# A change to a kernel

A Trainium2 kernel in raw Bass. Each change is traced through the code before it is run; then its result is given, and at the end why.

## The inputs

From the reference program:

~~~python
D_MODEL = 1024
BATCH = 1
SEQ = 256
DEPTH = 2
CONV_WIDTH = 512
CONV_K = 3
SSM_WIDTH = 512
SSM_GROUP = 16
SSM_GROUPS = SSM_WIDTH // SSM_GROUP
SSM_STATE = 64
DT_MIN = 0.001
DT_MAX = 0.1
ATTN_HEADS = 8
HEAD_DIM = 64
ATTN_WIDTH = ATTN_HEADS * HEAD_DIM
IDX_HEADS = 4
IDX_DIM = 64
TOPK_MAX = 256
Q_BLOCK = 128
ROPE_THETA = 10000.0
N_BRANCH = 3
D_FF_DENSE = 2816
N_EXPERTS = 8
TOP_K_EXPERTS = 2
D_FF_EXPERT = 3584
N_DENSE_LAYERS = (DEPTH + 1) // 2
N_MOE_LAYERS = DEPTH // 2
EPS = 1e-6
IN_SIZES = (CONV_WIDTH, CONV_WIDTH, CONV_WIDTH, SSM_WIDTH, ATTN_WIDTH, HEAD_DIM, HEAD_DIM,
            IDX_HEADS * IDX_DIM, IDX_DIM, IDX_HEADS, N_BRANCH * D_MODEL)
IN_COLS = sum(IN_SIZES)
kernel_name = "hybrid_conv_s5_dsa_moe_block"
~~~

The reference program's inputs, by name, type and shape:

~~~text
x: float32 [1, 256, 1024]
ln1_g: float32 [2, 1024]
w_in: float32 [2, 1024, 6084]
conv_w: float32 [2, 3, 512]
ssm_lam_re: float32 [2, 32, 64]
ssm_lam_im: float32 [2, 32, 64]
ssm_log_dt: float32 [2, 32]
ssm_b_re: float32 [2, 32, 64, 16]
ssm_b_im: float32 [2, 32, 64, 16]
ssm_c_re: float32 [2, 32, 16, 64]
ssm_c_im: float32 [2, 32, 16, 64]
ssm_d: float32 [2, 512]
ssm_w_glu: float32 [2, 512, 512]
q_norm_g: float32 [2, 64]
k_norm_g: float32 [2, 64]
w_out_a: float32 [2, 512, 1024]
w_out_b: float32 [2, 512, 1024]
w_out_c: float32 [2, 512, 1024]
w_o: float32 [2, 1024, 1024]
ln2_g: float32 [2, 1024]
ffn_w1: float32 [1, 1024, 2816]
ffn_w3: float32 [1, 1024, 2816]
ffn_w2: float32 [1, 2816, 1024]
router_w: float32 [1, 1024, 8]
moe_w1: float32 [1, 8, 1024, 3584]
moe_w3: float32 [1, 8, 1024, 3584]
moe_w2: float32 [1, 8, 3584, 1024]
~~~

## The kernel

This version passes the check below. Parts that the changes do not touch are left out, as marked.

~~~python
from contextlib import ExitStack
import numpy as np
import concourse.bass as bass
from concourse import mybir
ALU = mybir.AluOpType
ACT = mybir.ActivationFunctionType
F32 = mybir.dt.float32
F32R = mybir.dt.float32r
I32 = mybir.dt.int32
AX_X = mybir.AxisListType.X
P = 128
D = 1024
SEQ = 256
BLOCKS = SEQ // P
DEPTH = 2
KD = D // P
# ... lines 17 to 19 left out
GROUP = 16
STATE = 64
SCHUNKS = (SSM // GROUP) * STATE // P
# ... lines 23 to 27 left out
EXPERTS = 8
FF_EXPERT = 3584
EPS = 1e-6
SLOTS = 96
ROUNDS = -(-SEQ // SLOTS)
TILE = 32
TILES = SLOTS // TILE
NEG = -1e30
# ... lines 36 to 41 stand in the diff
RAW = 6
SPLIT = 3
# ... lines 44 to 53 stand in the diff
C_KV, C_Q, C_SU, C_AU, C_AC, C_AB, C_GA, C_OA, C_GC, C_OC, C_GB, C_GB2, C_GLU, C_GB3, C_OB, C_WO = (
    0, 2, 4, 6, 8, 10, 12, 16, 18, 22, 24, 26, 27, 28, 29, 31)
# ... lines 56 to 73 left out
def mixer_stream(w_in, w_out_a, w_out_b, w_out_c, w_glu, w_o, layer):
    wi = w_in[layer].rearrange("(k p) n -> p k n", p=P)
    stripe = lambda col, width: [(wi[:, 4 * h:4 * h + 4, col:col + width], (4, width)) for h in range(2)]
    rows = lambda w: [(w.rearrange("(k p) n -> p k n", p=P)[:, 2 * h:2 * h + 2, :], (2, D))
# ... lines 78 to 89 left out
    def step(self, ins):
        ins.then_inc(self.sem, 1)
        self.n += 1
    def join(self):
        self.eng.wait_ge(self.sem, self.n)
    def then(self, ins):
        self.step(ins)
        self.join()
def trunk(nc, x, gains, w_in, par, w_glu, w_out_a, w_out_b, w_out_c, w_o, rope, slot_ids, ffn_w1, ffn_w3, ffn_w2,
          router_w, moe_w1, moe_w3, moe_w2, table_store, out):
    with ExitStack() as ctx:
        def sb(name, shape, dt=F32, scope=ctx):
            return scope.enter_context(nc.sbuf_tensor(name, shape, dt))
        def sem(name):
            return ctx.enter_context(nc.semaphore(name))
        ps = ctx.enter_context(nc.psum_tensor("ps", [P, 8, HALF], F32))
        raw = sb("raw", [P, RAW, CHUNK])
# ... lines 107 to 115 left out
        ident = sb("ident", [P, P])
        ones = sb("ones", [P, P])
# ... lines 118 to 157 left out
        row_ofs = (row_of, keybias[0:SCHUNKS, :, :].rearrange("p b k -> p (b k)"))
# ... lines 159 to 168 stand in the diff
        with ExitStack() as dense_end:
            hid2_hi = sb("hid2_hi", [P, HALF], F32R, dense_end)
            sb("dense_gap", [P, 3 * HALF], F32, dense_end)
# ... lines 172 to 178 stand in the diff
        y_lo = sb("y_lo", [P, D], F32R, ffn)[0:SLOTS]
        router_sb = sb("router_sb", [P, KD, EXPERTS], F32, ffn)
        sel_r = sb("sel_r", [P, BLOCKS, EXPERTS], F32R, ffn)
        channel_gain = sb("channel_gain", [P, KD], F32, ffn)
        upper_r = sb("upper_r", [P, P], F32R, ffn)
        ones_r = sb("ones_r", [P, P], F32R, ffn)
        slot_id = sb("slot_id", [P, 2, P], F32, ffn)
        pick = sb("pick", [P, BLOCKS, P], F32, ffn)[:, :, 0:SLOTS]
        pickT = sb("pickT", [P, BLOCKS, P], F32R, ffn)[0:SLOTS]
# ... lines 188 to 193 left out
        most = sb("most", [P, 1], F32, ffn)
        most_i = sb("most_i", [1, 1], I32, ffn)
        token_of = sb("token_of", [P, 1], I32, ffn)
        token_id = sb("token_id", [P, BLOCKS], F32, ffn)
# ... lines 198 to 204 left out
        last_hidT = xgT_all[:, KD:2 * KD, :].rearrange("p k n -> p (k n)")[:, 0:WIDE]
        raw_full = [sem(f"raw_full{i}") for i in range(RAW)]
        hi_done, lo_done, used = sem("hi_done"), sem("lo_done"), sem("used")
# ... lines 208 to 226 left out
        S = {n: sem(n) for n in names}
# ... lines 228 to 232 left out
        def acc_before(rnd, e):
            return 1 + 2 * BLOCKS if rnd == 0 else ACC_FIRST + 4 * (EXPERTS * (rnd - 1) + e)
        def scattered_before(rnd, e):
# ... lines 236 to 241 stand in the diff
            k, w = shape
            return buf[:, n % (RAW if buf is raw else SPLIT), 0:k * w].rearrange("p (k n) -> p k n", k=k)
        def split_hi(act, n, turns=0, width=CHUNK):
            act.wait_ge(raw_full[n % RAW], 16 * (n // RAW + 1) + 16 * turns)
            if n >= NATIVE + SPLIT - 1:
                act.wait_ge(used, n - SPLIT + 1 + 6 * turns)
            act.activation(w_hi[:, n % SPLIT, 0:width], raw[:, n % RAW, 0:width], ACT.Copy)\
               .then_inc(hi_done, NATIVE + 1 if n == NATIVE else 1)
        def split_lo(dve, n, seen=None, width=CHUNK):
            dve.wait_ge(hi_done, n + 1 if seen is None else seen)
# ... lines 252 to 254 left out
        def value(eng, v):
            return v if isinstance(v, int) else eng.snap(v)
# ... lines 257 to 356 left out
        def s5_powers(eng, own, first=0, last=7):
# ... lines 358 to 371 left out
            for level in range(first, last):
# ... lines 373 to 390 left out
                last = eng.tensor_tensor(dst[:, 1, n:2 * n, :], by_re[:, 1], by_im[:, 0], ALU.add)
# ... lines 392 to 442 left out
        def state_at(q):
# ... lines 444 to 448 left out
            else:
                at = size * (q if q in (2, 3) else q - 4)
# ... lines 451 to 456 left out
        def flat(t):
            return t.rearrange("p a b -> p (a b)")
# ... lines 459 to 470 left out
        def _(sp):
            for b in range(BLOCKS):
                sp.dma_start(x_tok[:, b, :], x[0][b * P:(b + 1) * P, :]).then_inc(S[f"x_loaded{b}"], 16)
            def load(n, src, dst):
                if n >= RAW:
                    sp.wait_ge(used if n - RAW < NATIVE else lo_done, n - RAW + 1)
# ... lines 477 to 485 left out
            def load_at(n, turns, src, read=lo_done):
                free = value(sp, n - RAW + 1 + 6 * turns)
                sp.wait_ge(read, free)
                shape = tuple(src.shape[1:])
                sp.dma_start(slot_view(raw, n, shape), src).then_inc(raw_full[n % RAW], 16)
            def dense():
# ... lines 492 to 494 left out
                with sp.Fori(0, (DENSE_STRIPES - 1) // 2) as t:
                    for h in range(2):
                        m = n + 2 + 3 * h
                        col = sp.snap((2 * t + 1 + h) * DENSE_W)
                        row = sp.snap((2 * t + h) * 2)
# ... lines 500 to 503 left out
                load(last, w2d[:, 2 * (DENSE_STRIPES - 1):2 * DENSE_STRIPES, :], slot_view(raw, last, (2, D)))
            w1e = moe_w1[0].rearrange("e (k p) n -> p (e k) n", p=P)
            w3e = moe_w3[0].rearrange("e (k p) n -> p (e k) n", p=P)
            w2e = moe_w2[0].rearrange("e (k p) n -> p (e k) n", p=P)
            K2 = FF_EXPERT // P
# ... lines 509 to 537 stand in the diff
            mixer(0)
# ... lines 539 to 543 left out
            with sp.If(most_tokens > SLOTS):
                for rnd in range(1, ROUNDS):
                    experts(rnd)
                sp.wait_ge(S["acc_done"], acc_before(ROUNDS, 0))
            for i in range(4):
                half, b = i // 2, i % 2
                cols = slice(half * HALF, (half + 1) * HALF)
                sp.wait_ge(S["acc_done"], acc_before(0, EXPERTS - 1) + i + 1)
# ... lines 552 to 555 left out
        def _(pe):
# ... lines 557 to 561 left out
            def whole_columns(n, bank, k0, width, first, last, blocks=range(BLOCKS)):
# ... lines 563 to 568 left out
                if BLOCKS - 1 in blocks:
                    mm.then_inc(used, 1)
            def whole_channels(n, bank, k0, first, last):
# ... lines 572 to 578 left out
                mm.then_inc(used, 1)
            def columns(n, bank, k0, nk, width, first, last, seen=None):
                pe.wait_ge(lo_done, n + 1 if seen is None else seen)
# ... lines 582 to 587 left out
                mm.then_inc(used, 1)
            def channels(n, bank, k0, x_hi, x_lo, first, last):
# ... lines 590 to 600 left out
                mm.then_inc(used, 1)
# ... lines 602 to 836 left out
                def stripe(c, bank, half, width=HALF):
                    if c0 + c + half < NATIVE:
                        whole_columns(c0 + c + half, bank, 4 * half, width, half == 0, half == 1)
                        return
                    columns(c0 + c + half, bank, 4 * half, 4, width, half == 0, half == 1)
# ... lines 842 to 1014 left out
            def dense():
                n0 = DENSE0
                def up(n, i, turns, parts=(0, 1)):
                    for which in parts:
                        bank, read = ((0, S["sil_done"]), (1, S["hid_done"]))[which]
                        if i is not None:
                            pe.wait_ge(read, i)
                        pe.wait_ge(lo_done, n + which + 1 + 6 * turns)
                        hi, lo = (slot_view(w, n + which, (KD, DENSE_W)) for w in (w_hi, w_lo))
                        for k in range(KD):
                            for c in range(DENSE_W // P):
                                dst = ps[:, bank, c * SEQ:(c + 1) * SEQ]
                                cols = slice(c * P, (c + 1) * P)
                                pe.matmul(dst, hi[:, k, cols], hT_hi[:, k, :], start=k == 0 and c == 0, stop=False,
                                          skip_group_check=True)
                                pe.matmul(dst, lo[:, k, cols], hT_hi[:, k, :], start=False, stop=False,
                                          skip_group_check=True)
                                mm = pe.matmul(dst, hi[:, k, cols], hT_lo[:, k, :], start=False, stop=k == KD - 1,
                                               skip_group_check=True)
                        mm.then_inc(used, 1)
# ... lines 1035 to 1037 left out
                def first_up():
# ... lines 1039 to 1041 left out
                    pe.wait_ge(lo_done, n0 + 1)
# ... lines 1043 to 1055 left out
                    mm.then_inc(used, 1)
# ... lines 1057 to 1062 left out
                pairs = (DENSE_STRIPES - 1) // 2
                def stripe(t, h, spread=False):
                    m = n0 + 2 + 3 * h
                    i = 2 * t + 1 + h
                    up(m, i, t)
                    if spread:
                        spread_a(1)
                    pe.wait_ge(S["hidT_lo_done"], i)
                    rows(m + 2, 0, x_hi, x_lo, False, False, bank=4, seen=m + 3 + 6 * t)
# ... lines 1072 to 1077 left out
                pe.wait_ge(S["hidT_lo_done"], DENSE_STRIPES - 1)
                two_rows(n0 + DENSE_CHUNKS - 2, ((x_hi, x_lo, 0), (last_hi, last_lo, 0)), 4, S["x_parts"],
                         DENSE_STRIPES)
            def route():
                def logits_of(b):
                    dst = ps[:, 0, b * EXPERTS:(b + 1) * EXPERTS]
                    for k in range(KD):
# ... lines 1085 to 1087 left out
                        mm = pe.matmul(dst, y_back[:, b, 0, tok], router_sb[:, k, :], start=b == 0 and k == 0,
                                       stop=k == KD - 1, skip_group_check=True)
# ... lines 1090 to 1092 left out
                        pe.matmul(ps[:, 3, :], hT_hi[:, 0, 0:P], hT_hi[:, 0:2, :].rearrange("p k t -> p (k t)"),
                                  start=True, stop=True, skip_group_check=True)
# ... lines 1095 to 1112 stand in the diff
                n0 = MOE0 + rnd * EXPERTS * MOE_CHUNKS
                e0 = rnd * EXPERTS
                i0 = DENSE_STRIPES + e0 * MOE_STRIPES
                def loaded(m, turns):
                    pe.wait_ge(raw_full[m % RAW], 16 * (m // RAW + 1) + 16 * turns)
                def four_tiles(bank, x_of, w, first, last, wide=WIDE):
                    rest = HALF - wide
                    for g in range(TILES):
                        pe.matmul(ps[tile_rows(g), bank, 0:wide], x_of(g), w[:, 0:wide], start=first, stop=last,
                                  skip_group_check=True, tile_position=(0, TILE * g))
                    for g in range(TILES):
                        mm = pe.matmul(ps[SLOTS:P, bank, g * rest:(g + 1) * rest], x_of(g), w[:, wide:HALF],
                                       start=first and g == 0, stop=last, skip_group_check=True,
                                       tile_position=(0, SLOTS))
                    return mm
# ... lines 1128 to 1163 stand in the diff
                        for chunk in range(2):
                            m = n + chunk
# ... lines 1166 to 1172 stand in the diff
                                mm.then_inc(used, 1)
                        if half == 0:
                            mm.then_inc(S["y_half"], 1)
                def gather(e):
                    pe.wait_ge(S["pick_done"], BLOCKS * (e0 + e + 1))
                    if rnd == 0:
                        pe.wait_ge(S["h_rows_made"], BLOCKS)
                    for k in range(KD):
                        for b in range(BLOCKS):
                            mm = pe.matmul(ps[:, 6 + k // 4, (k % 4) * P:(k % 4) * P + SLOTS],
                                           h_all[:, b, k * P:k * P + P], pick[:, b, :],
                                           start=k % 4 == 0 and b == 0, stop=b == 1, skip_group_check=True)
                        if k % 4 == 3:
                            mm.then_inc(S["gather_ps"], 1)
                def find_tokens(e):
# ... lines 1188 to 1194 stand in the diff
                    pe.wait_ge(S["xg_loaded"], 16 * (e0 + e))
                    for k in range(KD):
                        tr = pe.transpose(ps[:, 6 + k // 4, (k % 4) * P:(k % 4) * P + SLOTS],
                                          xg_tok[:, k * P:k * P + P], ident[0:SLOTS, 0:SLOTS])
                        if k % 4 == 3:
# ... lines 1200 to 1206 stand in the diff
                    pe.wait_ge(S["pickT_done"], scattered + 1)
# ... lines 1208 to 1214 stand in the diff
                                           stop=True, skip_group_check=True)
# ... lines 1216 to 1265 stand in the diff
                gather(0)
# ... lines 1267 to 1274 stand in the diff
                else:
                    with pe.Fori(0, EXPERTS - 1) as e:
# ... lines 1277 to 1292 left out
        def _(act):
# ... lines 1294 to 1316 left out
            def turned_hi(i, b, ready, bank, done, halves=(0, 1)):
                for half in halves:
                    act.wait_ge(ready, 4 * i + 2 * b + half + 1)
                    act.activation(turned_of(hT_hi, b, half), turned_ps(bank, b, half), ACT.Copy).then_inc(done, 1)
# ... lines 1321 to 1325 left out
            def sigmoid_gate(layer, c, k, half):
                act.wait_ge(used, MIX0[layer] + c + 2)
# ... lines 1328 to 1582 left out
            def silu(i, after, width=HALF):
                act.wait_ge(used, after)
                act.wait_ge(S["hid_done"], i)
                act.activation(sil[:, 0:width], ps[:, 0, 0:width], ACT.Silu).then_inc(S["sil_done"], 1)
            def dense():
                n = DENSE0
                def made_hi(i, rows_used):
                    act.wait_ge(S["hid_done"], i + 1)
                    if rows_used is not None:
                        act.wait_ge(used, rows_used)
                    act.activation(hidT_hi[:, :], hid[:, :], ACT.Copy).then_inc(S["hidT_hi_done"], 1)
# ... lines 1594 to 1626 left out
                act.wait_ge(S["hid_done"], i + 2)
                act.activation(hid2_hi[:, :], hid[:, :], ACT.Copy).then_inc(S["hidT_hi_done"], 1)
            def route():
                act.wait_ge(S["upper_made"], 1)
                act.activation(upper_r[:, :], upper[:, :], ACT.Copy).then_inc(S["triangle_done"], 1)
# ... lines 1632 to 1644 left out
            def choice_exp():
                act.wait_ge(S["top_r"], 1)
                act.activation(flat(rt[:, 2]), flat(rt[:, 1]), ACT.Exp).then_inc(S["exp_r"], 1)
            def experts(rnd):
                n0 = MOE0 + rnd * EXPERTS * MOE_CHUNKS
                e0 = rnd * EXPERTS
                i0 = DENSE_STRIPES + e0 * MOE_STRIPES
                def xg(e):
# ... lines 1653 to 1695 stand in the diff
                            y(e, 0)
                            y(e, 1)
                        return
                    if rnd == 0:
# ... lines 1700 to 1711 stand in the diff
            mixer(0)
# ... lines 1713 to 1722 left out
        def _(dve):
            own = Chain(dve, dve_step)
            def add(i, b, half, bank, after=None):
                if (b, half) == (1, 1):
                    dve.wait_ge(used, after)
# ... lines 1728 to 1800 left out
            def add_skip(layer, c):
                dve.wait_ge(S["y_ps"], 2 * layer + c // 2 + 1)
                at = (c % 2) * SEQ
# ... lines 1804 to 2058 left out
            def times_up(sil_seen, w3_used, turned, width=HALF, lows=None):
                dve.wait_ge(S["sil_done"], sil_seen)
                dve.wait_ge(used, w3_used)
                if turned is not None:
                    dve.wait_ge(S["hidT_ps"], turned)
                if lows is not None:
                    dve.wait_ge(S["hidT_lo_done"], lows)
                dve.tensor_tensor(hid[:, 0:width], sil[:, 0:width], ps[:, 1, 0:width], ALU.mult)\
                   .then_inc(S["hid_done"], 1)
            def dense():
# ... lines 2069 to 2084 left out
                with dve.Fori(0, (DENSE_STRIPES - 3) // 2) as t:
                    hi_at = [dve.snap(n + 7 + k + 1 + 6 * t) for k in range(6)]
                    w3_at = [dve.snap(n + 4 + 3 * h + 6 * t) for h in range(2)]
# ... lines 2088 to 2105 left out
                dve.tensor_tensor(hid2_lo[:, :], hid[:, :], hid2_hi[:, :].bitcast(F32), ALU.subtract)\
                   .then_inc(S["hidT_lo_done"], 1)
            def route():
# ... lines 2109 to 2125 left out
                lg, shifted_l, ex, gt, eq, rank, keep, _, tmp = (rt[:, k] for k in range(9))
# ... lines 2127 to 2133 left out
                first, second = (rt8[:, :, k:k + 1].broadcast_to([P, BLOCKS, EXPERTS]) for k in range(2))
# ... lines 2135 to 2138 left out
                dve.tensor_reduce(rts[:, 0, :], gt, AX_X, ALU.add).then_inc(S["top_r"], 1)
# ... lines 2140 to 2144 left out
                for b in range(BLOCKS):
                    own.step(dve.scalar_tensor_tensor(keep[:, b, :], rank[:, b, :], rts[:, 1, b:b + 1], eq[:, b, :],
                                                      ALU.is_le, ALU.mult))
                own.join()
                dve.tensor_tensor(flat(sel_r[:, :, :]), flat(keep), flat(gt), ALU.add).then_inc(S["picked"], 1)
                dve.wait_ge(S["picked"], 1)
# ... lines 2151 to 2157 stand in the diff
                ex, tmp = rt[:, 2], rt[:, 8]
                dve.wait_ge(S["exp_r"], 1)
                own.then(dve.tensor_tensor(flat(tmp), flat(ex), flat(sel_r[:, :, :]).bitcast(F32), ALU.mult))
                own.then(dve.tensor_reduce(rts[:, 2, :], tmp, AX_X, ALU.add))
# ... lines 2162 to 2171 stand in the diff
                dve.memset(rt8[:, :, :], 0.0).then_inc(S["y_taken"], 1)
            def pick_slots(e, rnd):
                for b in range(BLOCKS):
                    slot = slot_of[:, b, bass.ds(e, 1)]
                    ids = slot_id[:, 0, 0:SLOTS]
# ... lines 2177 to 2181 left out
            def experts(rnd):
                n0 = MOE0 + rnd * EXPERTS * MOE_CHUNKS
                e0 = rnd * EXPERTS
                i0 = DENSE_STRIPES + e0 * MOE_STRIPES
                def xg(e):
                    seen = value(dve, 2 * (e0 + e) + 2)
                    dve.wait_ge(S["gather_ps"], seen)
                    dve.tensor_copy(xgT[:, 4:8, :], quarters(ps[:, 7, :])[:, :, 0:SLOTS]).then_inc(S["xg_second"], 1)
# ... lines 2190 to 2211 stand in the diff
                                      y_hi[:, at + Y_WIDE:at + HALF].bitcast(F32), ALU.subtract)\
                       .then_inc(S["y_lo_done"], 1)
                def add_to_x(e, last=False):
                    e_at, a_at = value(dve, scattered_before(rnd, e) + 1), value(dve, acc_before(rnd, e))
# ... lines 2216 to 2219 left out
                    dve.wait_ge(S["acc_done"], a_at)
                    for half in range(2):
                        if last and half == 1:
# ... lines 2223 to 2229 stand in the diff
                    if (k, b) == (0, 0):
                        dve.wait_ge(S["y_loaded"], 16 * 2 * BLOCKS)
                    if k > 0:
                        dve.wait_ge(S["acc_done"], 1 + BLOCKS * k)
                    dve.scalar_tensor_tensor(x_tok[:, b, :], y_back[:, b, k, :], gate_of_choice[:, k, b:b + 1],
# ... lines 2235 to 2259 stand in the diff
                        y(e, 0)
                        if rnd == 0:
                            add_rows(1, 1)
                        y(e, 1)
# ... lines 2264 to 2270 stand in the diff
                        add_to_x(e)
                dve.wait_ge(S["router_loaded"], 48)
                pick_slots(0, rnd)
# ... lines 2274 to 2281 stand in the diff
            gate_sq = flat(gate[:, :, :]).rearrange("p (b h d) -> p b h d", b=BLOCKS, d=HD)[:, :, 0:10, :]
            mixer(0)
# ... lines 2284 to 2293 left out
        def _(pool):
            own = Chain(pool, pool_step)
            def constants():
                for t in (ident, causal):
                    own.step(pool.memset(t[:, :], 0.0))
                pool.memset(ones[:, :], 1.0).then_inc(S["consts"], 1)
# ... lines 2300 to 2375 left out
            def places():
                rows, held, count, so_far, which, part = (place[:, k] for k in range(6))
# ... lines 2378 to 2510 left out
        rows = slice(STATE * odd, STATE * odd + STATE)
# ... lines 2512 to 2514 left out
        at = slice(32 * (j % 4) + GROUP * odd, 32 * (j % 4) + GROUP * odd + GROUP)
# ... lines 2516 to 2541 left out
~~~

## The check

Each version is built for the chip and then run in the instruction-level simulator with its race detector on. The run must end, and the outputs must be finite and agree with the reference within bounds. A version can fail by a data race, a semaphore race, a deadlock, NaN or inf, wrong values, a read of memory that it has not written, or a refusal by the build. The simulator fills memory that was never written with NaN and refuses most reads of bytes that still belong to an earlier tile.

## Change 1, to the kernel above

~~~diff
--- before.py
+++ after.py
@@ -36,6 +36,7 @@
 DEAD = -3e38
 HALF = 512
 WIDE = HALF * TILES // 4
+TOKEN_AT = HALF - 32
 Y_WIDE = WIDE + 4
 Y_REST = HALF - Y_WIDE
 CHUNK = 2048
@@ -44,10 +45,14 @@
 NATIVE = 6
 DENSE_W = 256
 DENSE_STRIPES = FF_DENSE // DENSE_W
-MOE_STRIPES = FF_EXPERT // HALF
+PAIR = 2 * HALF
+HALVES = (2, 2, 2, 1)
+MOE_STRIPES = len(HALVES)
+LAST = MOE_STRIPES - 1
 MIX_CHUNKS = 35
 DENSE_CHUNKS = 3 * DENSE_STRIPES
-MOE_CHUNKS = 6 * MOE_STRIPES
+MOE_CHUNKS = 6 * sum(HALVES)
+MOE_TURNS = MOE_CHUNKS // 6
 MIX0 = [0, MIX_CHUNKS + DENSE_CHUNKS]
 DENSE0 = MIX_CHUNKS
 MOE0 = 2 * MIX_CHUNKS + DENSE_CHUNKS
@@ -159,10 +164,14 @@
         mixed = h_tok
         scratch = probs
         ffn = ExitStack()
+        with ExitStack() as pairs:
+            sil_pair = sb("sil_pair", [P, 2 * WIDE], F32, pairs)
         sil = sb("sil", [P, HALF], F32, ffn)
         gain_ff = sb("gain_ff", [P, D], F32, ffn)
         zero_r = sb("zero_r", [P, P], F32R, ffn)
         upper = sb("upper", [P, P], F32, ffn)
+        with ExitStack() as pairs:
+            hid_pair = sb("hid_pair", [P, 2 * WIDE], F32, pairs)
         hid = sb("hid", [P, HALF], F32, ffn)
         hidT_hi = sb("hidT_hi", [P, HALF], F32R, ffn)
         hidT_lo = sb("hidT_lo", [P, HALF], F32R, ffn)
@@ -172,7 +181,7 @@
             hid2_lo = sb("hid2_lo", [P, HALF], F32R, dense_end)
         h_all = sb("h_all", [P, BLOCKS, D], F32, ffn)
         sb("low_gap", [P, HALF], F32, ffn)
-        hidT = sb("hidT", [P, 3 * HALF], F32, ffn)[:, 0:WIDE]
+        hidT = sb("hidT", [P, 3 * HALF], F32, ffn)[:, 0:2 * WIDE]
         xgT_all = sb("xgT", [P, 2 * KD, P], F32, ffn)
         xgT = xgT_all[:, 0:KD, 0:SLOTS]
         y_hi = sb("y_hi", [P, D], F32R, ffn)[0:SLOTS]
@@ -236,6 +245,8 @@
             return 0 if rnd == 0 else 1 + EXPERTS * (rnd - 1) + e
         def tile_rows(g):
             return slice(TILE * g, TILE * g + TILE)
+        def halves_of(t, halves):
+            return t[:, 0:halves * WIDE].rearrange("p (h n) -> p h n", h=halves)
         def quarters(t):
             return t.rearrange("p (k n) -> p k n", k=4)
         def slot_view(buf, n, shape):
@@ -509,29 +520,30 @@
             def experts(rnd):
                 n = MOE0 + rnd * EXPERTS * MOE_CHUNKS
                 def up(m, turns, w, e, t):
-                    col = value(sp, t * HALF)
-                    for half in range(2):
-                        row = value(sp, KD * e + 4 * half)
-                        load_at(m + half, turns, w[:, bass.ds(row, 4), bass.ds(col, HALF)], used)
+                    ks = 4 // HALVES[t]
+                    for c in range(KD // ks):
+                        row = value(sp, KD * e + ks * c)
+                        load_at(m + c, turns, w[:, bass.ds(row, ks), t * PAIR:t * PAIR + HALVES[t] * HALF], used)
                 def down(m, turns, e, t):
-                    for half in range(2):
-                        row = value(sp, K2 * e + 4 * t + 2 * half)
-                        load_at(m + half, turns, w2e[:, bass.ds(row, 2), :], used)
+                    for c in range(2 * HALVES[t]):
+                        row = value(sp, K2 * e + 8 * t + 2 * c)
+                        load_at(m + c, turns, w2e[:, bass.ds(row, 2), :], used)
                 def expert(e, last):
-                    with sp.Fori(1, MOE_STRIPES) as t:
-                        turns = MOE_STRIPES * e + t - 1
-                        up(n + 4, turns, w1e, e, t)
-                        up(n + 6, turns, w3e, e, t)
-                        down(n + 8, turns, e, t - 1)
-                    turns = MOE_STRIPES * e + MOE_STRIPES - 1
-                    if last:
-                        down(n + 4, turns, e, MOE_STRIPES - 1)
-                        return
-                    up(n + 4, turns, w1e, e + 1, 0)
-                    up(n + 6, turns, w3e, e + 1, 0)
-                    down(n + 8, turns, e, MOE_STRIPES - 1)
+                    turns = MOE_TURNS * e
+                    m = n + 8
+                    for t in range(1, MOE_STRIPES):
+                        up(m, turns, w1e, e, t)
+                        up(m + 2 * HALVES[t], turns, w3e, e, t)
+                        m += 4 * HALVES[t]
+                        down(m, turns, e, t - 1)
+                        m += 2 * HALVES[t - 1]
+                    if not last:
+                        up(m, turns, w1e, e + 1, 0)
+                        up(m + 4, turns, w3e, e + 1, 0)
+                        m += 8
+                    down(m, turns, e, LAST)
                 up(n, 0, w1e, 0, 0)
-                up(n + 2, 0, w3e, 0, 0)
+                up(n + 4, 0, w3e, 0, 0)
                 with sp.Fori(0, EXPERTS - 1) as e:
                     expert(e, False)
                 expert(EXPERTS - 1, True)
@@ -1095,18 +1107,18 @@
                 pe.wait_ge(S["router_scaled"], 1)
                 logits_of(0)
                 pe.wait_ge(S["upper_made"], 1)
-                pe.matmul(ps[:, 2, 24:25], upper[:, :], ones[:, 0:1], start=True, stop=True, skip_group_check=True)
+                pe.matmul(ps[:, 4, 24:25], upper[:, :], ones[:, 0:1], start=True, stop=True, skip_group_check=True)
                 turn_x(1, (1,))
                 logits_of(1).then_inc(S["logits_ps"], 1)
                 stay_awake(8)
                 pe.wait_ge(S["triangle_done"], 2)
                 pe.wait_ge(S["picked"], 1)
-                pe.matmul(ps[:, 2, 0:16], upper_r[:, :], sel_r[:, :, :].rearrange("p b e -> p (b e)"), start=False,
+                pe.matmul(ps[:, 4, 0:16], upper_r[:, :], sel_r[:, :, :].rearrange("p b e -> p (b e)"), start=False,
                           stop=False, skip_group_check=True)
-                pe.matmul(ps[:, 2, 8:16], ones_r[:, :], sel_r[:, 0, :], start=False, stop=True, skip_group_check=True)
-                pe.matmul(ps[:, 2, 16:24], ones_r[:, :], sel_r[:, 0, :], start=False, stop=False,
+                pe.matmul(ps[:, 4, 8:16], ones_r[:, :], sel_r[:, 0, :], start=False, stop=True, skip_group_check=True)
+                pe.matmul(ps[:, 4, 16:24], ones_r[:, :], sel_r[:, 0, :], start=False, stop=False,
                           skip_group_check=True)
-                pe.matmul(ps[:, 2, 16:24], ones_r[:, :], sel_r[:, 1, :], start=False, stop=True,
+                pe.matmul(ps[:, 4, 16:24], ones_r[:, :], sel_r[:, 1, :], start=False, stop=True,
                           skip_group_check=True).then_inc(S["rank_ps"], 1)
                 stay_awake(4)
             def experts(rnd):
@@ -1128,36 +1140,42 @@
                 def hidden_tile(t, c):
                     return lambda g: (t[:, c * P + TILE * g:c * P + TILE * g + TILE] if c < TILES else
                                       t[:, g * P + SLOTS:(g + 1) * P])
-                def up(n, which, i, turns, other_half=False):
+                def up(n, which, i, turns, halves, other_half=False):
                     pe.wait_ge(S["hid_done"] if which else S["sil_done"], i)
-                    for half in range(2):
-                        m = n + half
-                        if half == 1 and other_half:
+                    ks = 4 // halves
+                    for c in range(KD // ks):
+                        m = n + c
+                        if other_half and ks * c == 4:
                             pe.wait_ge(S["xg_second"], 1)
                         loaded(m, turns)
-                        for k in range(4):
-                            kk = 4 * half + k
-                            mm = four_tiles(which, lambda g: xgT[:, kk, tile_rows(g)],
-                                            slot_view(raw, m, (4, HALF))[:, k, :], kk == 0, kk == KD - 1)
+                        for k in range(ks):
+                            kk = ks * c + k
+                            w = slot_view(raw, m, (ks, HALF * halves))[:, k, :]
+                            for half in range(halves):
+                                mm = four_tiles(2 * which + half, lambda g: xgT[:, kk, tile_rows(g)],
+                                                w[:, half * HALF:(half + 1) * HALF], kk == 0, kk == KD - 1)
                         mm.then_inc(used, 1)
-                def turn_hidden(i):
+                def turn_hidden(i, halves):
                     pe.wait_ge(S["hid_done"], i + 1)
-                    for k in range(TILES):
-                        tr = pe.transpose(ps[:, 4, k * P:k * P + P], hid[:, k * P:k * P + P], ident[:, :])
+                    for half in range(halves):
+                        for k in range(TILES):
+                            at = half * WIDE + k * P
+                            tr = pe.transpose(ps[:, 6 + half, k * P:k * P + P], hid_pair[:, at:at + P], ident[:, :])
                     tr.then_inc(S["hidT_ps"], 1)
-                def down(n, i, turns, first=False, middle=None):
+                def down(n, i, turns, halves, first=False, middle=None):
                     pe.wait_ge(S["hidT_copied"], i - DENSE_STRIPES)
-                    for chunk in range(2):
+                    for chunk in range(2 * halves):
                         m = n + chunk
                         loaded(m, turns)
+                        turned = hidT[:, chunk // 2 * WIDE:(chunk // 2 + 1) * WIDE]
                         for k in range(2):
                             for half in range(2):
-                                mm = four_tiles(2 + half, hidden_tile(hidT, 2 * chunk + k),
+                                mm = four_tiles(4 + half, hidden_tile(turned, 2 * (chunk % 2) + k),
                                                 slot_view(raw, m, (2, D))[:, k, half * HALF:(half + 1) * HALF],
                                                 first and chunk == 0 and k == 0, False, Y_WIDE)
-                            if middle is not None and chunk == 0 and k == 0:
-                                middle()
                         mm.then_inc(used, 1)
+                        if middle is not None and chunk == 1:
+                            middle()
                 def last_down(n, i, turns):
                     pe.wait_ge(S["hidT_copied"], i - DENSE_STRIPES)
                     for half in range(2):
@@ -1166,7 +1184,7 @@
                             if half == 0:
                                 loaded(m, turns)
                             for k in range(2):
-                                mm = four_tiles(2 + half, hidden_tile(last_hidT, 2 * chunk + k),
+                                mm = four_tiles(4 + half, hidden_tile(last_hidT, 2 * chunk + k),
                                                 slot_view(raw, m, (2, D))[:, k, half * HALF:(half + 1) * HALF],
                                                 False, chunk == 1 and k == 1, Y_WIDE)
                             if half == 1:
@@ -1188,7 +1206,7 @@
                     pe.wait_ge(S["tokens_made"], 1)
                     pe.wait_ge(S["pick_done"], BLOCKS * (e0 + e + 1))
                     for b in range(BLOCKS):
-                        mm = pe.matmul(ps[0:SLOTS, 5, 0:1], pick[:, b, :], token_id[:, b:b + 1], start=b == 0,
+                        mm = pe.matmul(ps[0:SLOTS, 7, TOKEN_AT:TOKEN_AT + 1], pick[:, b, :], token_id[:, b:b + 1], start=b == 0,
                                        stop=b == 1, skip_group_check=True)
                     mm.then_inc(S["token_ps"], 1)
                 def turn_gathered(e):
@@ -1200,7 +1218,7 @@
                             tr.then_inc(S["gather_ps"], 1)
                 def turn_pick(e):
                     for b in range(BLOCKS):
-                        tr = pe.transpose(ps[0:SLOTS, 5, b * P:b * P + P], pick[:, b, :], ident[:, :])
+                        tr = pe.transpose(ps[0:SLOTS, 7, b * P:b * P + P], pick[:, b, :], ident[:, :])
                     tr.then_inc(S["pickT_ps"], 1)
                 def scatter(e, last):
                     scattered = scattered_before(rnd, e)
@@ -1208,7 +1226,7 @@
                     for half in range(2):
                         pe.wait_ge(S["y_lo_done"], 4 * scattered + 2 * half + 2)
                         for b in range(BLOCKS):
-                            dst = ps[:, 2 + half if b == 0 else 6 + half, :]
+                            dst = ps[:, 4 + half if b == 0 else 6 + half, :]
                             pe.matmul(dst, pickT[:, b, :], y_hi[:, half * HALF:(half + 1) * HALF], start=True,
                                       stop=False, skip_group_check=True)
                             mm = pe.matmul(dst, pickT[:, b, :], y_lo[:, half * HALF:(half + 1) * HALF], start=False,
@@ -1216,50 +1234,53 @@
                         if last and half == 0:
                             mm.then_inc(S["scatter_half"], 1)
                     mm.then_inc(S["scatter_ps"], 1)
-                def step(i, turns, middle=None, after=None):
-                    up(n0 + 4, 0, i + 1, turns)
-                    turn_hidden(i)
+                def step(n, i, turns, halves, turned, middle=None, after=None, free=None):
+                    up(n, 0, i + 1, turns, halves)
+                    if free is not None:
+                        pe.wait_ge(*free)
+                    turn_hidden(i, turned)
                     if middle is not None:
                         middle()
-                    up(n0 + 6, 1, i + 1, turns)
+                    up(n + 2 * halves, 1, i + 1, turns, halves)
                     if after is not None:
                         after()
                 def expert(e, last):
                     i = i0 + MOE_STRIPES * e
-                    turns = MOE_STRIPES * e
-                    step(i, turns)
+                    turns = MOE_TURNS * e
+                    n = n0 + 8
+                    scattered = scattered_before(rnd, e)
+                    step(n, i, turns, 2, 2, free=(S["acc_done"], acc_before(rnd, e)) if rnd > 0 else None)
                     if rnd == 0:
                         pe.wait_ge(S["y_taken"], 1 + 4 * e)
                     else:
                         pe.wait_ge(S["acc_done"], acc_before(rnd, e))
-                    down(n0 + 8, i + 1, turns, first=True)
-                    if last or rnd > 0:
+                    down(n + 8, i + 1, turns, 2, first=True)
+                    turns_pick = last or rnd > 0
+                    if turns_pick:
                         turn_pick(e)
-                    first = 2
-                    if rnd == 0 and not last:
-                        first = 3
-                        step(i + 1, turns + 1, middle=lambda: find_tokens(e + 1))
-                        down(n0 + 8, i + 2, turns + 1)
-                    with pe.Fori(first, MOE_STRIPES - 1) as t:
-                        step(i + t - 1, turns + t - 1)
-                        down(n0 + 8, i + t, turns + t - 1)
-                    t = MOE_STRIPES - 1
+                    n += 12
+                    step(n, i + 1, turns, 2, 2, middle=None if turns_pick else lambda: find_tokens(e + 1),
+                         free=(S["pickT_done"], scattered + 1) if turns_pick else None)
+                    down(n + 8, i + 2, turns, 2)
+                    n += 12
                     def next_tokens():
-                        if not last and rnd == 0:
-                            turn_gathered(e + 1)
-                        elif not last:
-                            pe.wait_ge(S["pickT_done"], scattered_before(rnd, e) + 1)
-                            gather(e + 1)
-                    step(i + t - 1, turns + t - 1, after=next_tokens)
-                    down(n0 + 8, i + t, turns + t - 1, middle=(lambda: turn_hidden(i + t)) if last else None)
+                        if not last:
+                            pe.wait_ge(S["hidT_copied"], i + 3 - DENSE_STRIPES)
+                            if rnd == 0:
+                                turn_gathered(e + 1)
+                            else:
+                                gather(e + 1)
+                    step(n, i + 2, turns, 1, 2, after=next_tokens)
+                    down(n + 4, i + 3, turns, 2, middle=(lambda: turn_hidden(i + 3, 1)) if last else None)
+                    n += 8
                     if last:
-                        last_down(n0 + 4, i + t + 1, turns + t)
+                        last_down(n, i + 4, turns)
                     else:
                         pe.wait_ge(S["xg_first"], e0 + e + 2)
                         pe.wait_ge(S["xg_second"], e0 + e + 2)
-                        step(i + t, turns + t)
-                        down(n0 + 8, i + t + 1, turns + t)
-                    if last or rnd > 0:
+                        step(n, i + 3, turns, 2, 1)
+                        down(n + 8, i + 4, turns, 1)
+                    if turns_pick:
                         scatter(e, last)
                 if rnd > 0:
                     pe.wait_ge(S["acc_done"], acc_before(rnd, 0))
@@ -1267,8 +1288,8 @@
                 pe.wait_ge(S["xg_first"], e0 + 1)
                 if rnd > 0:
                     pe.wait_ge(S["xg_second"], e0 + 1)
-                up(n0, 0, i0, 0, rnd == 0)
-                up(n0 + 2, 1, i0, 0)
+                up(n0, 0, i0, 0, 2, rnd == 0)
+                up(n0 + 4, 1, i0, 0, 2)
                 if rnd == 0:
                     for e in range(EXPERTS - 1):
                         expert(e, False)
@@ -1653,43 +1674,45 @@
                     act.wait_ge(S["gather_ps"], 2 * (e0 + e) + 1)
                     act.activation(xgT[:, 0:4, :], quarters(ps[:, 6, :])[:, :, 0:SLOTS], ACT.Copy)\
                        .then_inc(S["xg_first"], 1)
-                def up(i, t, turns):
-                    silu(i + t, n0 + 6 + 6 * turns, WIDE)
+                def silu_pair(i, after, halves):
+                    act.wait_ge(used, value(act, after))
+                    act.wait_ge(S["hid_done"], value(act, i))
+                    act.activation(halves_of(sil_pair, halves), ps[:, 0:halves, 0:WIDE], ACT.Silu)\
+                       .then_inc(S["sil_done"], 1)
                 def rows_out(e):
                     act.wait_ge(S["rows_stored"], 16 * e + 16)
                     rows = y_sb[:, :].rearrange("s (h n) -> s h n", h=2)
-                    act.activation(rows[:, :, 0:Y_WIDE], ps[0:SLOTS, 2:4, 0:Y_WIDE], ACT.Copy).then_inc(S["y_taken"], 1)
+                    act.activation(rows[:, :, 0:Y_WIDE], ps[0:SLOTS, 4:6, 0:Y_WIDE], ACT.Copy).then_inc(S["y_taken"], 1)
                     for g in range(TILES):
                         act.activation(rows[tile_rows(g), :, Y_WIDE:HALF],
-                                       ps[SLOTS:P, 2:4, g * Y_REST:(g + 1) * Y_REST],
+                                       ps[SLOTS:P, 4:6, g * Y_REST:(g + 1) * Y_REST],
                                        ACT.Copy).then_inc(S["y_taken"], 1)
                 def y(e, half):
                     at = half * HALF
                     moved = value(act, 6 * scattered_before(rnd, e) + 3 * half + 3)
-                    act.activation(y_hi[:, at:at + Y_WIDE], ps[0:SLOTS, 2 + half, 0:Y_WIDE], ACT.Copy)\
+                    act.activation(y_hi[:, at:at + Y_WIDE], ps[0:SLOTS, 4 + half, 0:Y_WIDE], ACT.Copy)\
                        .then_inc(S["y_hi_done"], 1)
                     for g in range(TILES):
                         act.activation(y_sb[tile_rows(g), at + Y_WIDE:at + HALF],
-                                       ps[SLOTS:P, 2 + half, g * Y_REST:(g + 1) * Y_REST], ACT.Copy)\
+                                       ps[SLOTS:P, 4 + half, g * Y_REST:(g + 1) * Y_REST], ACT.Copy)\
                            .then_inc(S["y_moved"], 1)
                     act.wait_ge(S["y_moved"], moved)
                     act.activation(y_hi[:, at + Y_WIDE:at + HALF], y_sb[:, at + Y_WIDE:at + HALF], ACT.Copy)\
                        .then_inc(S["y_hi_done"], 1)
                 def expert(e, last):
                     i = i0 + MOE_STRIPES * e
-                    turns = MOE_STRIPES * e
-                    up(i, 1, turns)
+                    n = n0 + 8 + MOE_CHUNKS * e
+                    silu_pair(i + 1, n + 4, 2)
                     if last or rnd > 0:
                         act.wait_ge(S["pickT_ps"], scattered_before(rnd, e) + 1)
-                        act.activation(flat(pickT[:, :, :]), ps[0:SLOTS, 5, 0:2 * P], ACT.Copy)\
+                        act.activation(flat(pickT[:, :, :]), ps[0:SLOTS, 7, 0:2 * P], ACT.Copy)\
                            .then_inc(S["pickT_done"], 1)
-                    with act.Fori(2, MOE_STRIPES) as t:
-                        up(i, t, turns + t - 1)
-                    t = MOE_STRIPES - 1
+                    silu_pair(i + 2, n + 16, 2)
+                    silu_pair(i + 3, n + 26, 1)
                     if not last:
                         xg(e + 1)
-                        up(i, t + 1, turns + t)
-                        act.wait_ge(used, n0 + 10 + 6 * (turns + t))
+                        silu_pair(i + 4, n + 36, 2)
+                        act.wait_ge(used, value(act, n + MOE_CHUNKS))
                         if rnd == 0:
                             rows_out(e)
                         else:
@@ -1700,12 +1723,12 @@
                         act.wait_ge(S["rows_stored"], 16 * EXPERTS)
                     act.wait_ge(S["y_half"], rnd + 1)
                     y(e, 0)
-                    act.wait_ge(used, n0 + 6 + 6 * (turns + t))
+                    act.wait_ge(used, value(act, n + MOE_CHUNKS - 8))
                     y(e, 1)
                 xg(0)
                 if rnd == 0:
                     choice_exp()
-                silu(i0, n0 + 2, WIDE)
+                silu_pair(i0, n0 + 4, 2)
                 with act.Fori(0, EXPERTS - 1) as e:
                     expert(e, False)
                 expert(EXPERTS - 1, True)
@@ -2151,7 +2174,7 @@
                 dve.memset(slot_of[:, :, :], -1.0).then_inc(S["acc_done"], 1)
                 dve.wait_ge(S["acc_done"], 1)
                 dve.wait_ge(S["rank_ps"], 1)
-                own.then(dve.tensor_tensor(flat(rank), ps[:, 2, 0:16], flat(sel_r[:, :, :]).bitcast(F32), ALU.mult))
+                own.then(dve.tensor_tensor(flat(rank), ps[:, 4, 0:16], flat(sel_r[:, :, :]).bitcast(F32), ALU.mult))
                 dve.tensor_scalar(slot_of[:, :, 0:EXPERTS], rank, -1.0, None, ALU.add).then_inc(S["slots_done"], 1)
                 dve.wait_ge(S["slots_done"], 1)
             def choice_gates():
@@ -2162,10 +2185,10 @@
                 own.then(dve.reciprocal(rts[:, 3, :], rts[:, 2, :]))
                 for b in range(BLOCKS):
                     own.step(dve.tensor_scalar(gate_of[:, b, :], tmp[:, b, :], rts[:, 3, b:b + 1], None, ALU.mult))
-                own.then(dve.tensor_reduce(most[:, :], ps[:, 2, 16:24], AX_X, ALU.max))
+                own.then(dve.tensor_reduce(most[:, :], ps[:, 4, 16:24], AX_X, ALU.max))
                 dve.tensor_copy(most_i[:, :], most[0:1, :]).then_inc(S["most_done"], 1)
-                own.step(dve.tensor_scalar(token_id[:, 0:1], ps[:, 2, 24:25], -1.0, None, ALU.add))
-                dve.tensor_scalar(token_id[:, 1:2], ps[:, 2, 24:25], float(P - 1), None, ALU.add)\
+                own.step(dve.tensor_scalar(token_id[:, 0:1], ps[:, 4, 24:25], -1.0, None, ALU.add))
+                dve.tensor_scalar(token_id[:, 1:2], ps[:, 4, 24:25], float(P - 1), None, ALU.add)\
                    .then_inc(S["tokens_made"], 1)
                 own.join()
                 dve.wait_ge(S["tokens_made"], 1)
@@ -2190,22 +2213,28 @@
                 def tokens(e):
                     seen = value(dve, e0 + e)
                     dve.wait_ge(S["token_ps"], seen)
-                    dve.tensor_copy(token_of[0:SLOTS, :], ps[0:SLOTS, 5, 0:1]).then_inc(S["token_done"], 1)
-                def hidden(seen, dst=hidT):
-                    dve.wait_ge(S["hidT_ps"], seen)
-                    dve.tensor_copy(dst, ps[:, 4, 0:WIDE]).then_inc(S["hidT_copied"], 1)
-                def stripe(i, t, turns):
-                    this = value(dve, i + t + 1)
-                    turned = value(dve, i + t - DENSE_STRIPES)
-                    w3_at = value(dve, n0 + 8 + 6 * turns)
-                    hidden(turned)
-                    times_up(this, w3_at, turned, WIDE)
+                    dve.tensor_copy(token_of[0:SLOTS, :], ps[0:SLOTS, 7, TOKEN_AT:TOKEN_AT + 1]).then_inc(S["token_done"], 1)
+                def hidden(seen, halves, dst=hidT):
+                    dve.wait_ge(S["hidT_ps"], value(dve, seen))
+                    dve.tensor_copy(halves_of(dst, halves), ps[:, 6:6 + halves, 0:WIDE]).then_inc(S["hidT_copied"], 1)
+                def times_pair(sil_seen, w3_used, turned, halves, lows=None):
+                    dve.wait_ge(S["sil_done"], value(dve, sil_seen))
+                    dve.wait_ge(used, value(dve, w3_used))
+                    if turned is not None:
+                        dve.wait_ge(S["hidT_ps"], value(dve, turned))
+                    if lows is not None:
+                        dve.wait_ge(S["hidT_lo_done"], lows)
+                    dve.tensor_tensor(halves_of(hid_pair, halves), halves_of(sil_pair, halves), ps[:, 2:2 + halves, 0:WIDE],
+                                      ALU.mult).then_inc(S["hid_done"], 1)
+                def stripe(at, w3_at, before, halves):
+                    hidden(at - DENSE_STRIPES, before)
+                    times_pair(at + 1, w3_at, at - DENSE_STRIPES, halves)
                 def y(e, half):
                     done = 4 * scattered_before(rnd, e) + 2 * half
                     first, second = value(dve, done + 1), value(dve, done + 2)
                     at = half * HALF
                     dve.wait_ge(S["y_hi_done"], first)
-                    dve.tensor_tensor(y_lo[:, at:at + Y_WIDE], ps[0:SLOTS, 2 + half, 0:Y_WIDE],
+                    dve.tensor_tensor(y_lo[:, at:at + Y_WIDE], ps[0:SLOTS, 4 + half, 0:Y_WIDE],
                                       y_hi[:, at:at + Y_WIDE].bitcast(F32), ALU.subtract).then_inc(S["y_lo_done"], 1)
                     dve.wait_ge(S["y_hi_done"], second)
                     dve.tensor_tensor(y_lo[:, at + Y_WIDE:at + HALF], y_sb[:, at + Y_WIDE:at + HALF],
@@ -2223,7 +2252,7 @@
                             dve.wait_ge(S["scatter_ps"], e_at)
                         for b in range(BLOCKS):
                             dst = x_tok[:, b, half * HALF:(half + 1) * HALF]
-                            dve.scalar_tensor_tensor(dst, ps[:, 2 + half if b == 0 else 6 + half, :],
+                            dve.scalar_tensor_tensor(dst, ps[:, 4 + half if b == 0 else 6 + half, :],
                                                      gate_of[:, b, bass.ds(e, 1)], dst, ALU.mult, ALU.add)\
                                .then_inc(S["acc_done"], 1)
                 def add_rows(k, b):
@@ -2235,25 +2264,20 @@
                                              x_tok[:, b, :], ALU.mult, ALU.add).then_inc(S["acc_done"], 1)
                 def expert(e, last):
                     i = i0 + MOE_STRIPES * e
-                    turns = MOE_STRIPES * e
-                    stripe(i, 1, turns)
+                    n = n0 + 8 + MOE_CHUNKS * e
+                    stripe(i + 1, n + 8, 2, 2)
                     if not last:
                         if rnd > 0:
                             dve.wait_ge(S["pickT_ps"], value(dve, scattered_before(rnd, e) + 1))
                         pick_slots(value(dve, e + 1), rnd)
-                    first = 2
+                    stripe(i + 2, n + 20, 2, 2)
                     if rnd == 0 and not last:
-                        first = 3
-                        stripe(i, 2, turns + 1)
                         tokens(e + 1)
-                    with dve.Fori(first, MOE_STRIPES - 1) as t:
-                        stripe(i, t, turns + t - 1)
-                    t = MOE_STRIPES - 1
                     if last and rnd == 0:
                         add_rows(0, 0)
-                    stripe(i, t, turns + t - 1)
+                    stripe(i + 3, n + 28, 2, 1)
                     if last:
-                        hidden(value(dve, i + t + 1 - DENSE_STRIPES), last_hidT)
+                        hidden(i + 4 - DENSE_STRIPES, 1, last_hidT)
                         if rnd == 0:
                             add_rows(0, 1)
                             add_rows(1, 0)
@@ -2264,7 +2288,7 @@
                         add_to_x(e, True)
                         return
                     xg(e + 1)
-                    stripe(i, t + 1, turns + t)
+                    stripe(i + 4, n + 40, 1, 2)
                     if rnd > 0:
                         y(e, 0)
                         y(e, 1)
@@ -2274,8 +2298,8 @@
                 xg(0)
                 if rnd == 0:
                     choice_gates()
-                times_up(i0 + 1, n0 + 4, i0 - DENSE_STRIPES if rnd else None, WIDE,
-                         lows=None if rnd else DENSE_STRIPES)
+                times_pair(i0 + 1, n0 + 8, i0 - DENSE_STRIPES if rnd else None, 2,
+                           lows=None if rnd else DENSE_STRIPES)
                 with dve.Fori(0, EXPERTS - 1) as e:
                     expert(e, False)
                 expert(EXPERTS - 1, True)
~~~

### Trace

1. Hunks in order.
 - Constants: TOKEN_AT=480, PAIR=1024, HALVES=(2,2,2,1), MOE_STRIPES 7→4, MOE_CHUNKS=42, MOE_TURNS=7.
 - SBUF: `sil_pair` and `hid_pair` (768 floats each) are opened and closed before `sil` and `hid`; `hidT` is sliced to 768 of 1536.
 - `halves_of` helper added.
 - SP: chunk order, unrolled stripes.
 - Route: rank, count and token-number matmuls go from bank 2 to bank 4.
 - PE: w1 in banks 0,1; w3 in 2,3; y in 4,5; turned hidden in 6,7; tokens and pick transposes from bank 5 to bank 7; new `free` waits.
 - ACT: `silu_pair`, y banks, `used` thresholds.
 - DVE: `hidden`, `times_pair`, tokens at bank 7 column 480, thresholds, y banks.

2. Chunk numbering on SP, relative to n. First w1 is 0..3 and w3 4..7. In `expert`, t=1 gives w1 8..11, w3 12..15, down(0) 16..19. t=2 gives 20..23, 24..27, down(1) 28..31. t=3 (one half) gives 32,33, 34,35, down(2) 36..39. The next expert's stripe 0 is 40..47, down(3) 48,49. The advance is 42, a multiple of RAW=6, so `turns = MOE_TURNS * e` gives 16·7 per expert on every `raw_full`. The last expert takes 40,41; the total is 8+7·42+34=336=8·42. A chunk holds 2×1024 or 4×512 floats, exactly 2048. The final w2 rows are 24..27 of 28. SP is consistent.

3. PE against that order: `n = n0 + 8`; step 8..15, `down(n + 8)` 16..19; n=20, step to 27, down 28..31; n=32, a one-half step 32..35, `down(n + 4)` 36..39; n=40, step to 47, down 48,49, or `last_down` 40,41. `used` rises once per chunk in the same order.
 ACT thresholds n+4, +16, +26, +36 mean n0+12, 24, 34, 44, each the end of a w1. DVE +8, +20, +28, +40 mean n0+16, 28, 36, 48, each the end of a w3. `MOE_CHUNKS - 8` means n0+42, the end of `last_down`. All agree.

4. Do banks 0..3 get overwritten early? `up` for w1 waits `sil_done` i+1, after `silu_pair` of stripe i has read banks 0 and 1. w3 waits `hid_done` i+1, after `times_pair` has read 2 and 3. Each half opens its own bank with kk==0. `ps[:, 0:halves, 0:WIDE]` is [P,2,384] or [P,1,384], matching `halves_of`. A read spanning PSUM banks is allowed on trn2 by the Trainium skill's page of advanced engine details. No fault here.

5. Overlaid SBUF. `sil_pair` covers `sil` and, if the stack reuses the address as `dense_end` does, 256 floats of `gain_ff`. The first write is behind `used` n0+4, behind `xg_first`, behind `gather`, which waits `h_rows_made`. The readers of `gain_ff` are in left-out lines; if they make those rows, they are ordered. `hid_pair` reaches into `hidT_hi`, a dense operand; its first write waits `used` n0+8 and `hidT_lo_done`. Before each later write, `hidT_ps` shows the previous pair was transposed. `hidT` is rewritten only after `hidT_ps` from a turn that PE issues behind the previous `down`, and matmuls complete in program order.

6. Route in bank 4. The column-24 matmul has start=True, the later ones start=False into disjoint columns, as in bank 2. Whether `turn_x(1, (1,))` touches bank 4 is in left-out lines. The first `down` into bank 4 waits `y_taken` 1, incremented by the `rt8` memset after DVE's reads of rank, `most` and `token_id`. The printed readers are covered.

7. Banks 6 and 7 under pick transposes and gathering. `turn_pick` follows `down(n + 8, i + 1...)`, which waited `hidT_copied`; the next turn carries `free=(S["pickT_done"], scattered + 1)`. `turn_gathered` and `gather` now wait `hidT_copied` i+3-11. The step after them waits `xg_first` and `xg_second`. In later rounds the first turn waits `acc_done`, so the scatter results in 6 and 7 have been read. The last expert's middle turn runs inside a `down` that waited for the copy of stripe i+2. These are closed by real waits.

8. Tokens, round 0, expert 0, i=11. In `step(n, i + 1, ...)` with i+1=12, PE runs `turn_hidden(12, 2)`: three transposes into bank 6, three into bank 7, then `hidT_ps` reaches 2. The middle is `find_tokens(1)`. It waits `tokens_made` 1 and `pick_done` 4, then writes `ps[0:SLOTS, 7, TOKEN_AT:TOKEN_AT + 1]`.
 What does DVE do then? `stripe(i + 1, ...)`, then `pick_slots(1)`, which brings `pick_done` to 4, then `stripe(i + 2, ...)`. The last one's `hidden(2, 2)` waits `hidT_ps` 2 and copies `ps[:, 6:6 + halves, 0:WIDE]`, so it reads bank 7 on all 128 partitions.
 Does anything put `find_tokens` behind that copy? `pick_done` 4 precedes it in DVE order, and `tokens_made` is from routing. No `hidT_copied` wait stands between turn and middle. Nothing puts the copy behind `token_ps` either, since `tokens(e + 1)` comes after the whole stripe. Both are released by the end of the same transposes, so they meet closely.

9. Do disjoint columns (0..383 against 480) save it? The bytes do not overlap, so values would survive on a byte view. But the Trainium skill's page on PSUM says a TensorE write and a VectorE access in one bank and one 32-partition quadrant collide even at disjoint columns, and that this must be guarded by bank × quadrant. The token matmul covers quadrants 0..2, all read by the copy. The old code had tokens in bank 5 and turned hidden in bank 4, so this pairing did not exist.

10. The reverse direction: DVE's `tokens(1)` reads bank 7 column 480 after `times_pair` has raised `hid_done` to 14. PE's `turn_hidden(13, 2)` in the third step waits exactly `hid_done` 14 and then transposes into bank 7. No wait on `token_done` lies in front. This is a second unordered same-bank pair, repeated for experts 0..6.

11. Correction of scope for the `y` path: DVE's first `y_lo` read covers partitions 0..95 of bank 4+half, while ACT's moves read 96..127, so the quadrants differ. That pattern respects the quadrant rule and stays clean.

12. Weighing. Counts, chunk order, shapes and operand rules agree, and no circular wait appears. The open fault is bank 7 shared by token numbers and turned hidden values, with PE write and DVE copy unordered on the first expert of round 0. It comes as a PSUM bank conflict, before any wrong value could reach an output. The remaining doubt is whether the detector judges by bank or by bytes. The forecast is a data race reported on bank 7.

Verdict before the run: it fails with a data race (chance of passing: 33 in 100).

### Result

The version failed with a data race.

~~~text
PsumBankConflict: PSUM bank conflict (core 0): DVE READ(ps) and the earlier PE WRITE(ps) both use PSUM bank 7, partitions 0-31, and nothing orders them: the earlier instruction is PE instruction #4593 and engine DVE is only synchronized with PE instructions through #4591.
Prior Instruction I-5776 :  PE Matmult out=[dt.float32@ps_set+4064:[[4096, 96], [1, 1]]] in=[dt.float32@token_id_set+1:[[2, 128], [1, 1]], dt.float32@pick_set+128:[[256, 128], [1, 96]]] start_tensor_calc=False stop_tensor_calc=True tile_size=(128, 128) tile_position=(0, 0)  update:S[token_ps]++1
Current Instruction I-20796 : DVE TensorCopy wait:S[hidT_ps]>=R[DVE_tmp_20793] out=[dt.float32@hidT_set:[[1536, 128], [1, 768]]] in=[dt.float32@ps_set+3072:[[4096, 128], [512, 2], [1, 384]]]  update:S[hidT_copied]++1
~~~

## Trying a fix

Steps 8 to 10 already found this. `S[token_ps]++1` marks the PE write as `find_tokens`; the DVE read waiting `hidT_ps` is `hidden`. Both use bank 7, partitions 0-31. The repair needs `hidT_copied` before the token matmul and, for step 10's reverse pair, `token_done` before the third step's turn.

~~~diff
--- before.py
+++ after.py
@@ -1260,5 +1260,8 @@
                         turn_pick(e)
                     n += 12
-                    step(n, i + 1, turns, 2, 2, middle=None if turns_pick else lambda: find_tokens(e + 1),
+                    def tokens_of_next():
+                        pe.wait_ge(S["hidT_copied"], i + 2 - DENSE_STRIPES)
+                        find_tokens(e + 1)
+                    step(n, i + 1, turns, 2, 2, after=None if turns_pick else tokens_of_next,
                          free=(S["pickT_done"], scattered + 1) if turns_pick else None)
                     down(n + 8, i + 2, turns, 2)
@@ -1271,5 +1274,6 @@
                             else:
                                 gather(e + 1)
-                    step(n, i + 2, turns, 1, 2, after=next_tokens)
+                    step(n, i + 2, turns, 1, 2, after=next_tokens,
+                         free=None if turns_pick else (S["token_done"], e + 1))
                     down(n + 4, i + 3, turns, 2, middle=(lambda: turn_hidden(i + 3, 1)) if last else None)
                     n += 8
~~~

The token matmul now follows the copy of the turned pair, and the third turn follows the read of column 480. DVE reaches `tokens(e + 1)` after the w3 chunks that PE has already finished, so neither wait should close a circle. `token_done` is taken to rise once per call. The risks are faults that the first report hid: the overlay of `gain_ff`, bank 4 in routing, or a left-out user of banks 5 to 7. A pass is somewhat more likely than not. Chance of passing: 66 in 100.

The patched version passed the check.

The run confirms that both bank 7 pairs are ordered in the simulator; the patched version was not run on a chip. The patch cures the fault. It gives up the token matmul's place between the turn and w3, so that matmul cannot run before w3. Another place is behind `down(n + 8, i + 2, turns, 2)`, which already waits for the same copy; the `token_done` wait would still be needed. No run tested either wait alone.

## Why change 1 failed

The deciding rule, from the message and the Trainium skill's page on PSUM, goes by bank and quadrant, so disjoint columns do not protect a pair of engines. Before the change, the token numbers were in bank 5 and the turned hidden values in bank 4. The change puts both in bank 7, and no wait orders the token matmul and DVE's copy of the turned pair. A chip would be harmed on overlap: for a TensorE write against a VectorE read in one bank and quadrant, the page gives error 1004 and mostly wrong data in the read.

The trace in hindsight. Step 8 decided it, and step 9 supplied the bank rule; both hold. The result settles step 12's doubt: the checker reports the shared bank and partitions although the columns are disjoint.

Step 10's second pair, `tokens(1)` against `turn_hidden(13, 2)`, was not the pair reported. The patched version orders it with `free=None if turns_pick else (S["token_done"], e + 1)`. That fault alone was not run.

Step 5 on the readers of `gain_ff` and step 6 on `turn_x(1, (1,))` rested on left-out lines. The pass of the patched version, which keeps both, shows no failure there in the simulator.

To carry over. When a change moves a small PSUM result into a bank that another stage now uses, check both directions of every cross-engine pair on that bank and quadrant for a wait, even where the columns are disjoint.
